# A change to a kernel

A Trainium2 kernel in raw Bass. Each change is traced through the code before it is run; then its result is given, and at the end why.

## The inputs

From the reference program:

~~~python
D_MODEL = 1024
BATCH = 1
SEQ = 256
DEPTH = 2
N_EVEN = (DEPTH + 1) // 2
N_ODD = DEPTH // 2
D_A = D_MODEL // 2
A_CONV = 3
D_B = D_MODEL // 2
POOL_WINDOWS = (2, 4, 8, 16)
POOL_GROUPS = len(POOL_WINDOWS)
POOL_GC = D_B // POOL_GROUPS
EV_IN = 3 * D_A + D_B
EV_MIX = D_A + D_B
D_C = D_MODEL // 2
HEAD_DIM = 64
H_C = D_C // HEAD_DIM
Q_BLOCK = 128
D_D = D_MODEL // 2
D_CONV = 31
OD_IN = 3 * D_C + H_C + 2 * D_D
OD_MIX = D_C + D_D
D_FF = int(math.ceil((8 * D_MODEL / 3) / 256) * 256)
ALPHA = (2.0 * DEPTH) ** 0.25
BETA = (8.0 * DEPTH) ** -0.25
LN_EPS = 1e-5
ATTN_HEADS = 8
ATTN_WIDTH = ATTN_HEADS * HEAD_DIM
GLA_HEADS = 4
GLA_DK = 64
GLA_DV = 128
GLA_K_WIDTH = GLA_HEADS * GLA_DK
GLA_V_WIDTH = GLA_HEADS * GLA_DV
GLA_GATE_RANK = 16
GLA_TAU = 16.0
GLA_CHUNK = 64
MIX_WIDTH = ATTN_WIDTH + GLA_V_WIDTH
IN_WIDTH = 3 * ATTN_WIDTH + 2 * GLA_K_WIDTH + 2 * GLA_V_WIDTH + GLA_GATE_RANK
D_FF_2 = -(-8 * D_MODEL // (3 * 256)) * 256
ROPE_THETA = 500000.0
def setup_inputs(seed=0):
    out = dict(first_inputs(seed))
    for name, value in second_inputs(seed + 1).items():
        if name != "x":
            out[name + "_2"] = value
    return out
def setup_inputs(seed=0):
    import zlib
    import numpy as np
    out = dict(_drawn_inputs(seed))
    spreads = {}
    factors = {'od_cn_b': 3.993}
    for name, (base, spread) in spreads.items():
        noise = np.random.default_rng([zlib.crc32(name.encode()), seed]).standard_normal(out[name].shape)
        drawn = base * np.exp(spread * noise) if base else spread * noise
        out[name] = __import__('jax').numpy.asarray(drawn.astype(out[name].dtype))
    for name, factor in factors.items():
        out[name] = (out[name] * factor).astype(out[name].dtype)
    return out
~~~

## The kernel

This version passes the check below. Parts that the changes do not touch are left out, as marked.

~~~python
from contextlib import ExitStack
import concourse.bass as bass
from concourse import mybir
ALU = mybir.AluOpType
ACT = mybir.ActivationFunctionType
AX_X = mybir.AxisListType.X
F32 = mybir.dt.float32
F32R = mybir.dt.float32r
I32 = mybir.dt.int32
P = 128
D = 1024
SEQ = 256
NT = SEQ // P
KD = D // P
CH = 512
# ... lines 16 to 21 left out
ALPHA = (2.0 * DEPTH) ** 0.25
# ... lines 23 to 27 left out
MASKED = -1e30
TAPS = 31
# ... lines 30 to 41 left out
LAYERS = ("even", "odd", "hyb", "hyb")
# ... lines 43 to 51 left out
LEVELS = (128, 64, 32, 16, 8, 4, 2, 1)
C_IDENT = 0
C_ONE = C_IDENT + P
C_CAUSAL = C_ONE + 1
C_DIL = C_CAUSAL + P
C_COS = C_DIL + 3 * P
C_SIN = C_COS + NT * ROPE_HALF
C_LEVEL = C_SIN + NT * ROPE_HALF
C_POOL = C_LEVEL + (len(LEVELS) - 1) * P
C_EYE = C_POOL + len(WINDOWS) * PAD
N_CONST = C_EYE + 32
R_EVCONV, R_PSCALE, R_DW, R_DWB, R_CNG, R_CNB, R_GLAB = 0, 3, 4, 35, 36, 37, 38
N_ROWS = 39
PROW = 16 * 7
PARAMS = 16 * 9
N_W = 12
HALVED = 3
LOOP = 3
MOVE_AFTER = {3: NC - 4, 7: NC - 3, 11: NC - 2, 13: NC - 1}
def shape_constants():
    import numpy as np
    c = np.zeros((P, N_CONST), np.float32)
    i = np.arange(P)
    c[:, C_IDENT:C_IDENT + P] = np.eye(P)
    c[:, C_ONE] = 1.0
    c[:, C_CAUSAL:C_CAUSAL + P] = np.where(i[:, None] >= i[None, :], 0.0, -MASKED)
    def dilated(dist):
        n = sum(((dist >= 0) & (dist <= w) & (dist % d == 0)).astype(np.int64) for w, d in DILATED)
        return np.where(n > 0, -np.log(np.maximum(n, 1)), -MASKED)
    near = i[:, None] - i[None, :]
    c[:, C_DIL:C_DIL + P] = dilated(near)
    c[:, C_DIL + P:C_DIL + 2 * P] = dilated(near + P)
    c[:, C_DIL + 2 * P:C_DIL + 3 * P] = dilated(near)
    inv = np.float32(ROPE_THETA) ** (-(np.arange(ROPE_HALF, dtype=np.float32) * 2.0) / np.float32(2 * ROPE_HALF))
    ang = np.arange(SEQ, dtype=np.float32)[:, None] * inv.astype(np.float32)[None, :]
    for t in range(NT):
# ... lines 88 to 98 left out
def tap_quads(taps):
    import numpy as np
    quads = np.zeros((4 * QUADS, HALF), np.float32)
    quads[:TAPS] = taps
# ... lines 103 to 106 left out
        self.sem, self.per, self.layers = sem, per, layers
    def at(self, layer, i):
        return self.layers.index(layer) * self.per + i + 1
class Chain:
    def __init__(self, eng, sem):
        self.eng, self.sem, self.n = eng, sem, 0
    def step(self, ins):
        self.n += 1
        ins.then_inc(self.sem, 1)
        return self.n
    def settle(self, n=None):
        self.eng.wait_ge(self.sem, self.n if n is None else n)
# ... lines 119 to 124 left out
def blocks_kernel(nc, a, out):
    ctx = ExitStack()
    with ctx:
        top = [1280]
        def place(name, shape, dt, at=None):
            size = 4
            for n in shape[1:]:
                size *= n
            if at is None:
                at = top[0]
                top[0] += (size + 31) // 32 * 32
            return nc.alloc_sbuf_tensor_at(name, list(shape), dt, offset=at), at
        w_hi, _ = place("w_hi", [P, N_W, 2 * CH], F32R)
        w_lo, at_wl = place("w_lo", [P, N_W, 2 * CH], F32R)
        raw, _ = place("raw", [P, N_W, 2 * CH], F32, at_wl)
        x, _ = place("x", [P, NT, D], F32)
        a_hi, at_a = place("a_hi", [P, KD, SEQ], F32R)
        a_lo, _ = place("a_lo", [P, KD, SEQ], F32R)
        h_hi, at_h = place("h_hi", [P, KF, SEQ], F32R)
        h_lo, at_hl = place("h_lo", [P, KF, SEQ], F32R)
        rows, at_rows = place("rows", [P, 3, D], F32)
        nbuf, _ = place("nbuf", [P, D], F32)
        const, _ = place("const", [P, N_CONST], F32)
        pcol, _ = place("pcol", [P, 4, N_ROWS], F32)
        w_up, _ = place("w_up", [2 * RANK, 2, SEQ], F32)
        tiny_hi, _ = place("tiny_hi", [P, KD, GATES], F32R)
        tiny_lo, _ = place("tiny_lo", [P, KD, GATES], F32R)
        low_w, _ = place("low_w", [P, KD, 2, 2, RANK], F32R)
        fbias, _ = place("fbias", [GATES, 1], F32)
        quads, _ = place("quads", [P, 2, QUADS, 4], F32)
        stat, _ = place("stat", [P, 160], F32)
        silu, at_s = place("silu", [P, 2, NT, FC], F32)
        glu, _ = place("glu", [P, 2, NT, FC], F32)
        turned, _ = place("turned", [P, LOOP, 4, 2, NT, 32], F32)
        moved, _ = place("moved", [P, LOOP, 4, 2 * NT, 32], F32)
        assert top[0] <= nc.SBUF_PARTITION_SIZE_BYTES, top[0]
        tiny_raw, _ = place("tiny_raw", [P, KD, TINY_W], F32, at_s)
        prow, _ = place("prow", [N_ROWS, HALF], F32, at_s + 4096)
        squares, _ = place("squares", [P, D], F32, at_s)
        Y_LO = KF - KD
        at_m = at_h + KD * SEQ * 4
        def scratch(name, shape, slot):
            return place(name, shape, F32, int(at_m + 4096 * slot))[0]
        def late(name, shape, byte):
            return place(name, shape, F32, at_a + byte)[0]
        p_qk = scratch("p_qk", [P, NT, D], 0)
        qT, _ = place("qT", [P, 4, SEQ], F32, at_hl + Y_LO * SEQ * 4)
        kT, _ = place("kT", [P, 4, SEQ], F32, at_h)
        p_v = scratch("p_v", [P, NT, CH], 2)
        y_tok = scratch("y_tok", [P, NT, CH], 6)
        N_PROBS = 4
        probs = late("probs", [P, N_PROBS, 3 * P], 0)
        probsT = late("probsT", [P, 2, 3 * P], 6144)
        o_bias, _ = place("o_bias", [P, HEADS, 3 * P], F32, at_rows + 4 * D)
# ... lines 179 to 189 left out
        e_u, _ = place("e_u", [P, 4, PAD + SEQ], F32, at_h)
        e_sA, _ = place("e_sA", [P, 4, PAD + SEQ], F32, at_hl + Y_LO * SEQ * 4)
        e_edge, _ = place("e_edge", [P, 4, PAD], F32, at_hl + (Y_LO + 5) * SEQ * 4)
        PADT = TAPS - 1
# ... lines 194 to 197 left out
        o_pad = scratch("o_pad", [P, 2, PADT + SEQ], 4.125)
# ... lines 199 to 201 left out
        o_acc = (*(scratch(f"o_acc{b}", [P, SEQ], 6.5 + b / 4) for b in range(2)),
# ... lines 203 to 207 left out
        o_f, _ = place("o_f", [GATES, 4, SEQ], F32, at_s)
# ... lines 209 to 213 left out
        g_z, _ = place("g_z", [P, 2, SEQ], F32, at_s)
        g_e, _ = place("g_e", [P, 2, SEQ], F32, at_s + 2048)
        g_b, _ = place("g_b", [P, 2, SEQ], F32, at_s + 4096)
        g_lowT, _ = place("g_lowT", [2 * RANK, SEQ], F32, at_s + 6400)
        g_x = scratch("g_x", [P, 2, 2, SEQ], 6)
        g_att, _ = place("g_att", [P, 2 * GLA_H, P], F32, at_h + 4 * SEQ * 4)
        g_far, _ = place("g_far", [P, GLA_H, P], F32, at_hl + (Y_LO + 4) * SEQ * 4)
# ... lines 221 to 242 left out
        FFN_BUF = (0, 1, 0)
# ... lines 244 to 264 left out
        def sem(name):
            return ctx.enter_context(nc.semaphore(name))
        every = list(range(len(LAYERS)))
        attn = [1, 2, 3]
        hyb = [2, 3]
        def stage(name, per, layers=None):
            return Stage(sem(name), per, every if layers is None else layers)
# ... lines 272 to 280 left out
        h_turned, h_high, h_low = stage("h_turned", NC), stage("h_high", NC), stage("h_low", NC)
        bounds = list(range(NB))
        x_turned, x_high, x_low = (stage(n, 4, bounds) for n in ("x_turned", "x_high", "x_low"))
        acc_read = stage("acc_read", NT, bounds)
        spread = stage("spread", NT, [k for k in bounds if is_ln[k]])
        half_squared, half_gained, squared = (
            stage(n, NT, [k for k in bounds if not is_ln[k]]) for n in ("half_squared", "half_gained", "squared"))
        scaled = stage("scaled", NT, bounds)
        spread2 = stage("spread2", NT, [k for k in bounds if pre[k]])
        scaled2 = stage("scaled2", NT, [k for k in bounds if pre[k]])
        x_sum = stage("x_sum", NT, [k for k in bounds if pre[k]])
        x_ready = stage("x_ready", 2 * NT, bounds)
        act_step, dve_step, pool_step = sem("act_step"), sem("dve_step"), sem("pool_step")
        set_up, tiny_high, params_turned, params_out = sem("set_up"), sem("tiny_high"), sem("params_turned"), sem("params_out")
        tiny_done = sem("tiny_done")
        e_turned, e_act, e_dve = stage("e_turned", 10, [0]), stage("e_act", 4, [0]), stage("e_dve", 4, [0])
        e_pooled, e_high, e_low = stage("e_pooled", 1, [0]), stage("e_high", 6, [0]), stage("e_low", 6, [0])
        o_gated, o_turned, o_padded = stage("o_gated", 3, [1]), stage("o_turned", 3, [1]), stage("o_padded", 1, [1])
        o_fsum, o_fbiased, o_fcum = (stage(n, 1, [1]) for n in ("o_fsum", "o_fbiased", "o_fcum"))
        o_soft = stage("o_soft", 1, [1])
# ... lines 301 to 309 stand in the diff
        logits, lows, weighed = stage("logits", HEADS, attn), stage("lows", HEADS, attn), stage("weighed", HEADS, attn)
        p_turned, attended = stage("p_turned", HEADS, attn), stage("attended", HEADS, attn)
        tile_attended = stage("tile_attended", 1, attn)
        p_even, p_odd_a, p_odd_v = stage("p_even", HEADS // 2, attn), stage("p_odd_a", HEADS // 2, [1]), stage("p_odd_v", HEADS // 2, hyb)
        shared = stage("shared", NT, attn)
        a_spread, a_scaled, a_normed = (stage(n, NT, hyb) for n in ("a_spread", "a_scaled", "a_normed"))
        y_turned, y_high, y_low = stage("y_turned", 4, attn), stage("y_high", 4, attn), stage("y_low", 4, attn)
        l_sum, l_out, z_done, z_out, z_log = (stage(n, 1, hyb) for n in ("l_sum", "l_out", "z_done", "z_out", "z_log"))
        gqk_turned, gqk_out = stage("gqk_turned", 2, hyb), stage("gqk_out", 2, hyb)
        NL = len(LEVELS)
        g_diff, g_exp, g_scaled = (stage(n, NL, hyb) for n in ("g_diff", "g_exp", "g_scaled"))
        g_pair, g_kept = stage("g_pair", NL + 1, hyb), stage("g_kept", NL + 1, hyb)
        g_done, g_spread, g_rooted, g_normed = (stage(n, NT, hyb) for n in ("g_done", "g_spread", "g_rooted", "g_normed"))
        def w_in(l):
            return a["ev_w_in"][0] if l == 0 else a["od_w_in"][0] if l == 1 else a["w_in_2"][l - 2]
# ... lines 325 to 386 left out
        prow_rows = (
            (R_EVCONV, a["ev_conv_w"][0]), (R_PSCALE, a["ev_pool_scale"]), (R_DW, a["od_dw_w"][0]), (R_DWB, a["od_dw_b"]),
# ... lines 389 to 391 left out
        def _(sp):
# ... lines 393 to 421 left out
            for l in every:
                win = w_in(l).rearrange("(k p) n -> k p n", p=P)
                for c, col in enumerate(COLS[l]):
                    for q in range(4):
# ... lines 426 to 430 left out
                        if (l, c, q) == (0, 0, 3):
                            for row, src in prow_rows:
                                sp.dma_start(prow[row:row + src.shape[0], :], src).then_inc(prow_in, 16)
# ... lines 434 to 452 left out
        def _(pe):
# ... lines 454 to 590 left out
            def turn_x(kk, t):
                src = nbuf[:, :] if pre[kk - 1] else x[:, t, :]
                for h in range(2):
                    pe.wait_ge(x_ready.sem, x_ready.at(kk - 1, 2 * t + h))
                    for b in range(4):
                        tr = nc.tensor.transpose(tb[:, h, P * b:P * (b + 1)],
                                                 src[:, CH * h + P * b:CH * h + P * (b + 1)], ident)
                    tr.then_inc(x_turned.sem, 1)
            def turn_blocks(bank, src, col, st):
                for b in range(2):
                    for t in range(NT):
                        tr = nc.tensor.transpose(tb[:, bank, SEQ * b + P * t:SEQ * b + P * (t + 1)],
                                                 src[:, t, col + P * b:col + P * (b + 1)], ident)
                tr.then_inc(st.sem, 1)
            def turn_tile(bank, src, st):
                for b in range(4):
                    tr = nc.tensor.transpose(ps[:, bank, P * b:P * (b + 1)], src[:, P * b:P * (b + 1)], ident)
# ... lines 608 to 666 left out
            def odd_hook(c, q):
                if (c, q) == (0, 2):
                    tiny(1, 2, o_fsum)
                if (c, q) == (2, 0):
                    pe.wait_ge(o_gated.sem, o_gated.at(1, 0))
                    turn_blocks(0, o_d1, 0, o_turned)
                if (c, q) == (2, 1):
                    pe.wait_ge(o_gated.sem, o_gated.at(1, 1))
                    pe.wait_ge(o_fbiased.sem, o_fbiased.at(1, 0))
                    turn_quads(2, 0)
                if (c, q) == (2, 3):
                    pe.wait_ge(o_gated.sem, o_gated.at(1, 2))
                    pe.wait_ge(o_padded.sem, o_padded.at(1, 0))
                    turn_quads(0, 1)
                if (c, q) == (3, 2):
                    pe.wait_ge(o_fbiased.sem, o_fbiased.at(1, 0))
                    pe.wait_ge(a_out, out_at(1, 2, 1))
                    turn_qk(1, 0)
                if (c, q) == (4, 1):
                    pe.wait_ge(a_out, out_at(1, 3, 1))
                    pe.wait_ge(q_out.sem, q_out.at(1, 1))
                    turn_qk(1, 1)
# ... lines 689 to 694 stand in the diff
                turn_conv(1)
                pe.wait_ge(y_low.sem, y_low.at(1, 0))
                out_units(1, range(3), 0)
                pe.wait_ge(y_low.sem, y_low.at(1, 1))
                for t in range(NT):
                    pe.wait_ge(o_normed.sem, o_normed.at(1, t))
                    turn_tile(y_part(1, 2 + t)[2], o_z[:, t, :], y_turned)
                out_units(1, range(3, 4), 0)
                pe.wait_ge(shared.sem, shared.at(1, 1))
                out_units(1, range(1), 1)
                pe.wait_ge(y_low.sem, y_low.at(1, 2))
                out_units(1, range(4, KD), 0)
                out_units(1, range(1, 4), 1)
                pe.wait_ge(y_low.sem, y_low.at(1, 3))
                out_units(1, range(4, KD), 1)
            def turn_conv(t):
                for b in range(4):
                    tr = nc.tensor.transpose(tb[:, 2 + t, P * b:P * (b + 1)], o_acc[b][:, P * t:P * (t + 1)], ident)
                tr.then_inc(o_back.sem, 1)
# ... lines 714 to 832 left out
            def turn_quads(bank, i):
# ... lines 834 to 837 left out
                tr.then_inc(o_turned.sem, 1)
# ... lines 839 to 850 left out
            def attention(l):
                pe.wait_ge(q_out.sem, q_out.at(l, 1))
                pe.wait_ge(k_out.sem, k_out.at(l, 1))
                pair_logits(l, 0)
                pe.wait_ge(a_out, out_at(l, NA[l] - 1, 1))
                tap_quads_of(range(FIRST_QUADS))
                pair_logits(l, 1)
                head_turn(l, 0)
                head_turn(l, 1)
                for j in range(HEADS // 2):
                    tap_quads_of(range(FIRST_QUADS + PAIR_QUADS * j, FIRST_QUADS + PAIR_QUADS * (j + 1)))
                    if j == HEADS // 2 - 1:
                        last_values(l)
                        break
                    head_values(l, 2 * j)
                    if j + 2 < HEADS // 2:
                        pair_logits(l, j + 2)
                    head_values(l, 2 * j + 1)
                    head_turn(l, 2 * j + 2)
                    head_turn(l, 2 * j + 3)
# ... lines 871 to 898 left out
            def turn_y(l, ready, first, tiles=range(NT)):
                src = g_o if ready is g_normed else o_tok if LAYERS[l] == "odd" else y_tok
                for t in tiles:
                    pe.wait_ge(ready.sem, ready.at(l, t))
                    turn_tile(y_part(l, first + t)[2], src[:, t, :], y_turned)
# ... lines 904 to 934 left out
        def _(act):
# ... lines 936 to 959 left out
            def load_rows(k):
# ... lines 961 to 964 left out
                for slot, col, row in norm_rows(k):
                    if (k, slot) != (2, 1):
                        act.dma_start(rows[:, slot, col:col + row.shape[0]], row.partition_broadcast(P)).then_inc(rows_in, 16)
            def boundary(k, t):
                l, ffn = divmod(k, 2)
                def settle(before):
                    if pre[k]:
                        act.wait_ge(spread2.sem, spread2.at(k, before))
                    elif not is_ln[k]:
                        act.wait_ge(squared.sem, squared.at(k, before))
                if t == 1:
                    settle(0)
# ... lines 977 to 995 left out
                if t == 1:
                    settle(1)
# ... lines 998 to 1006 left out
                tile_done(act, t, l, "A", c)
# ... lines 1008 to 1019 left out
            def even_step(c):
                if c == 1:
                    act.wait_ge(params_turned, 1)
                    nc.scalar.activation(pcol[:, :, :], tb[:, 3, 0:4 * N_ROWS].rearrange("p (b r) -> p b r", b=4),
# ... lines 1024 to 1031 left out
            def even_rest():
                for g in range(4):
                    act.wait_ge(e_turned.sem, e_turned.at(0, 6 + g // 2))
                    nc.scalar.activation(h_hi[:, 4 + g, :], tb[:, g // 2, SEQ * (g % 2):SEQ * (g % 2 + 1)], ACT.Copy,
                                         scale=pcol[:, g, R_PSCALE:R_PSCALE + 1]).then_inc(e_high.sem, 1)
# ... lines 1037 to 1045 left out
            def odd_step(c, end):
                if c == 1:
# ... lines 1048 to 1051 left out
                    act.wait_ge(o_turned.sem, o_turned.at(1, 0))
                    act.wait_ge(o_gated.sem, o_gated.at(1, 2))
                    nc.scalar.activation(o_pad[:, :, PADT:], blocks(0), ACT.Copy).then_inc(o_padded.sem, 1)
# ... lines 1055 to 1067 left out
            def log_sigmoid_part(z, z_abs, e, soft, ready, done, l):
                act.wait_ge(ready.sem, ready.at(l, 0))
                chain.step(nc.scalar.activation(z_abs, z, ACT.Abs))
                chain.settle()
                chain.step(nc.scalar.activation(e, z_abs, ACT.Exp, scale=-1.0))
                chain.settle()
                nc.scalar.activation(soft, e, ACT.Ln, bias=1.0).then_inc(done.sem, 1)
            def odd_rest():
                attention(1)
                for slot, col, row in norm_rows(2)[1:]:
                    act.dma_start(rows[:, slot, col:col + row.shape[0]], row.partition_broadcast(P)).then_inc(rows_in, 16)
                for i in range(2):
                    act.wait_ge(o_tapped.sem, o_tapped.at(1, i))
                    nc.scalar.activation(o_acc[2 + i][:, :], acc[:, 1 + 2 * i, 0:SEQ], ACT.Identity,
                                         bias=pcol[:, 2 + i, R_DWB:R_DWB + 1]).then_inc(o_fourth.sem, 1)
                split_y(1, (0, 1))
                feed(U_C[1] + 4)
                for t in range(NT):
                    act.wait_ge(y_turned.sem, y_turned.at(1, 2 + t))
                    for b in range(4):
                        ins = nc.scalar.activation(o_y[:, t, b, :], tb[:, t, P * b:P * (b + 1)], ACT.Silu,
                                                   scale=pcol[:, b, R_CNG:R_CNG + 1], bias=pcol[:, b, R_CNB:R_CNB + 1])
                        if b < 3:
                            chain.step(ins)
                    ins.then_inc(o_silu.sem, 1)
                    chain.settle()
# ... lines 1094 to 1096 left out
            def hyb_step(l, c, end):
                if c == 0:
# ... lines 1099 to 1102 left out
                    for b in range(2):
                        col = 2 * (l - 2) + b
                        ins = nc.scalar.activation(g_z[:, b, :], tb[:, 2, SEQ * b:SEQ * (b + 1)], ACT.Identity,
                                                   bias=pcol[:, col, R_GLAB:R_GLAB + 1])
                        if b == 0:
                            chain.step(ins)
                    ins.then_inc(z_out.sem, 1)
                    chain.settle()
# ... lines 1111 to 1136 left out
            def linear_squares(l, t):
                act.wait_ge(g_done.sem, g_done.at(l, t))
                for h in range(GLA_H):
                    ins = nc.scalar.activation(nbuf[:, CH * t + P * h:CH * t + P * (h + 1)],
                                               acc[:, 1 + 2 * t, GLA_DV * h:GLA_DV * (h + 1)], ACT.Square,
                                               accum_out=g_ssq[:, t, h:h + 1])
                ins.then_inc(g_spread.sem, 1)
# ... lines 1144 to 1147 left out
            def spread_quads(i, bank):
                act.wait_ge(o_turned.sem, o_turned.at(1, 1 + i))
                turned = tb[:, bank:bank + 2, :].rearrange("p k (b n) -> p (k b) n", b=2)
                for j in range(4):
                    rows_j, n = slice(32 * j, 32 * (j + 1)), min(SEQ, XW - PADT + j)
                    nc.scalar.activation(o_x[i][rows_j, :, PADT - j:PADT - j + n], turned[rows_j, :, 0:n],
# ... lines 1154 to 1163 left out
            def weights(l, h):
                at = h % N_PROBS
                act.wait_ge(lows.sem, lows.at(l, h))
                for t, part in enumerate((slice(0, P), slice(P, 3 * P))):
                    ins = nc.scalar.activation(probs[:, at, part], probs[:, at, part], ACT.Exp, scale=-1.0,
                                               bias=low_of[:, at, t:t + 1], accum_out=total[:, t, h:h + 1])
                ins.then_inc(weighed.sem, 1)
            def attention(l):
                for j in range(HEADS // 2):
                    weights(l, 2 * j)
                    weights(l, 2 * j + 1)
                    turned_weights(l, 2 * j)
                    turned_weights(l, 2 * j + 1)
# ... lines 1177 to 1203 left out
            def ffn_split(l, c, r, n):
                act.wait_ge(moved_in[r], n)
                dst = h_hi[:, :, :].rearrange("p (c b) (t a j) -> p c (b t) a j", b=2, t=NT, a=4)[:, c, :, :, :]
                src = moved[:, r, :, :, :].rearrange("p a f j -> p f a j")
                nc.scalar.activation(dst, src, ACT.Copy).then_inc(h_high.sem, 1)
# ... lines 1209 to 1220 left out
            for l in every:
# ... lines 1222 to 1268 left out
                if l == 0:
                    act.dma_start(const[:, P:C_POOL], a["shape_consts"][:, P:C_POOL]).then_inc(const_in, 16)
                    act.dma_start(quads[:, :, :, :].rearrange("p b q g -> p (b q g)"), a["dw_quads"]).then_inc(quads_in, 16)
# ... lines 1272 to 1286 left out
        def _(dve):
# ... lines 1288 to 1313 left out
            def boundary(k, t, first=0, second=0):
# ... lines 1315 to 1321 left out
                if is_ln[k]:
                    for h in range(2):
                        xh = x[:, t, CH * h:CH * (h + 1)]
                        ins = V.scalar_tensor_tensor(xh, xh, ALPHA, acc[:, 2 * t + h, :], ALU.mult, ALU.add)
                        if h == 0:
                            chain.step(ins)
                    ins.then_inc(acc_read.sem, 1)
                    for h in range(2):
                        if h == 0:
                            chain.settle()
# ... lines 1332 to 1334 left out
                    chain.settle()
                    V.bn_aggr(mv[:, t, :], bn[:, t, :, :].rearrange("p h s -> p (h s)")).then_inc(spread.sem, 1)
                    dve.wait_ge(spread.sem, spread.at(k, t))
                    chain.step(V.scalar_tensor_tensor(xt, xt, mv[:, t, 0:1], rows[:, 0, :], ALU.subtract, ALU.mult))
                    chain.settle()
# ... lines 1340 to 1342 left out
                    for h in range(2):
                        part = slice(CH * h, CH * (h + 1))
                        ins = V.scalar_tensor_tensor(xt[:, part], xt[:, part], rstd[:, t:t + 1], rows[:, 1, part], ALU.mult, ALU.add)
                        if not pre[k]:
                            ins.then_inc(x_ready.sem, 1)
                        elif h == 0:
                            chain.step(ins)
                    if pre[k]:
                        chain.settle()
                else:
                    if t == 1 and k + 1 < NB:
                        dve.wait_ge(x_turned.sem, x_turned.at(k + 1, 1))
                    if (k, t) == (NB - 1, 1):
                        V.tensor_tensor(nbuf[:, 0:CH], acc[:, 2 * t, :], rows[:, 0, 0:CH], ALU.mult).then_inc(half_gained.sem, 1)
                        dve.wait_ge(half_gained.sem, half_gained.at(k, t))
                        dve.wait_ge(squared.sem, squared.at(k, t))
                        V.tensor_tensor(nbuf[:, CH:D], acc[:, 2 * t + 1, :], rows[:, 0, CH:D], ALU.mult).then_inc(acc_read.sem, 1)
                    else:
                        V.tensor_tensor(nbuf[:, CH:D], acc[:, 2 * t + 1, :], rows[:, 0, CH:D], ALU.mult).then_inc(half_gained.sem, 1)
                        dve.wait_ge(half_squared.sem, half_squared.at(k, t))
                        V.tensor_tensor(nbuf[:, 0:CH], acc[:, 2 * t, :], rows[:, 0, 0:CH], ALU.mult).then_inc(acc_read.sem, 1)
                    dve.wait_ge(acc_read.sem, acc_read.at(k, t))
                    dve.wait_ge(scaled.sem, scaled.at(k, t))
                    if k == NB - 1:
                        for h in range(2):
                            part = slice(CH * h, CH * (h + 1))
                            V.scalar_tensor_tensor(xt[:, part], nbuf[:, part], rstd[:, t:t + 1], xt[:, part], ALU.mult,
                                                   ALU.add).then_inc(x_ready.sem, 1)
                        dve.wait_ge(x_ready.sem, x_ready.at(k, 2 * t + 1))
                        return
                    ins = V.scalar_tensor_tensor(xt, nbuf[:, :], rstd[:, t:t + 1], xt, ALU.mult, ALU.add)
                if not pre[k]:
                    dve.wait_ge(x_ready.sem, x_ready.at(k, 2 * t + 1))
                else:
                    ins.then_inc(x_sum.sem, 1)
# ... lines 1378 to 1380 left out
                    if t == 0:
                        chain.step(V.tensor_tensor(nbuf[:, :], xt, pre_row(k), ALU.mult))
                        chain.settle()
# ... lines 1384 to 1386 left out
                    for h in range(2):
                        part = slice(CH * h, CH * (h + 1))
                        if t == 0:
                            V.tensor_scalar(nbuf[:, part], nbuf[:, part], rstd2[:, t:t + 1], None, ALU.mult).then_inc(x_ready.sem, 1)
                        else:
                            V.scalar_tensor_tensor(nbuf[:, part], xt[:, part], rstd2[:, t:t + 1], pre_row(k)[:, part], ALU.mult,
                                                   ALU.mult).then_inc(x_ready.sem, 1)
# ... lines 1394 to 1404 left out
            def even_step(c):
                if c == 1:
                    for i in range(2):
                        dve.wait_ge(e_act.sem, e_act.at(0, i))
                        dve.wait_ge(e_turned.sem, e_turned.at(0, 3))
                        V.tensor_tensor(e_m[:, 2 * i:2 * i + 2, :], blocks(2 + i), e_cT[:, 2 * i:2 * i + 2, :], ALU.mult).then_inc(e_dve.sem, 1)
                    dve.wait_ge(e_dve.sem, e_dve.at(0, 1))
                    for tap in range(3):
                        chain.settle()
                        for b in range(4):
                            w = pcol[:, b, R_EVCONV + 2 - tap:R_EVCONV + 3 - tap]
                            if tap == 0:
                                chain.step(V.tensor_scalar(e_y[:, b, :], e_m[:, b, :], w, None, ALU.mult))
                            else:
                                chain.step(V.scalar_tensor_tensor(e_y[:, b, tap:], e_m[:, b, 0:SEQ - tap], w, e_y[:, b, tap:],
                                                                  ALU.mult, ALU.add))
                if c == 2:
# ... lines 1422 to 1424 left out
                    chain.settle()
                    W = PAD + SEQ
                    chain.step(V.tensor_tensor(e_sA[:, :, 1:W], e_u[:, :, 1:W], e_u[:, :, 0:W - 1], ALU.add))
                    chain.settle()
                    chain.step(V.tensor_tensor(e_sB[:, 1:4, 3:W], e_sA[:, 1:4, 3:W], e_sA[:, 1:4, 1:W - 2], ALU.add))
                    chain.settle()
                    chain.step(V.tensor_tensor(e_sA[:, 2:4, 7:W], e_sB[:, 2:4, 7:W], e_sB[:, 2:4, 3:W - 4], ALU.add))
                    chain.settle()
                    chain.step(V.tensor_tensor(e_sB[:, 3, 15:W], e_sA[:, 3, 15:W], e_sA[:, 3, 7:W - 8], ALU.add))
                    chain.settle()
                    dve.wait_ge(const_in, 16 * 2)
                    sums = (e_sA, e_sB, e_sA, e_sB)
                    for g in range(4):
                        chain.step(V.tensor_tensor(e_edge[:, g, :], sums[g][:, g, PAD:2 * PAD],
                                                   const[:, C_POOL + PAD * g:C_POOL + PAD * (g + 1)], ALU.mult))
                        chain.step(V.scalar_tensor_tensor(e_pool[:, g, :], sums[g][:, g, PAD:], 1.0 / WINDOWS[g], e_u[:, g, PAD:],
                                                          ALU.mult, ALU.subtract))
                    chain.settle()
                    V.tensor_tensor(e_pool[:, :, 0:PAD], e_edge[:, :, :], e_u[:, :, PAD:2 * PAD], ALU.subtract).then_inc(e_pooled.sem, 1)
            def even_rest():
                for g in range(4):
                    dve.wait_ge(e_high.sem, e_high.at(0, 1 + 2 * (g // 2)))
                    V.scalar_tensor_tensor(h_lo[:, Y_LO + 4 + g, :], tb[:, g // 2, SEQ * (g % 2):SEQ * (g % 2 + 1)],
                                           pcol[:, g, R_PSCALE:R_PSCALE + 1], h_hi[:, 4 + g, :].bitcast(F32),
                                           ALU.mult, ALU.subtract).then_inc(e_low.sem, 1)
                feed(U_B[0] + 4)
                for i in range(2):
                    dve.wait_ge(e_turned.sem, e_turned.at(0, 8 + i))
                    V.tensor_tensor(e_y[:, 2 * i:2 * i + 2, :], blocks(2 + i), e_y[:, 2 * i:2 * i + 2, :], ALU.mult).then_inc(e_dve.sem, 1)
                for i in range(2):
                    dve.wait_ge(e_high.sem, e_high.at(0, 4 + i))
                    V.tensor_tensor(h_lo[:, Y_LO + 2 * i:Y_LO + 2 * i + 2, :], e_y[:, 2 * i:2 * i + 2, :],
                                    h_hi[:, 2 * i:2 * i + 2, :].bitcast(F32), ALU.subtract).then_inc(e_low.sem, 1)
                feed(U_C[0])
                narrow_low()
                feed(U_C[0] + 2)
            def narrow_low():
                dve.wait_ge(tiny_high, 1)
# ... lines 1463 to 1469 stand in the diff
                    k, b = taps.pop(0)
                    w, src = pcol[:, b, R_DW + k:R_DW + k + 1], o_pad[:, b, k:k + SEQ]
                    if k == 0:
                        ins = V.tensor_scalar(o_acc[b][:, :], src, w, pcol[:, b, R_DWB:R_DWB + 1], ALU.mult, ALU.add)
                    else:
                        chain.settle(tap_step[b])
                        ins = V.scalar_tensor_tensor(o_acc[b][:, :], src, w, o_acc[b][:, :], ALU.mult, ALU.add)
                    if taps:
                        tap_step[b] = chain.step(ins)
                    else:
                        ins.then_inc(o_conv.sem, 1)
            def edges(i):
                dve.wait_ge(o_turned.sem, o_turned.at(1, 2 * i))
                for j in range(4):
                    chain.step(V.memset(o_x[i][32 * j:32 * (j + 1), :, 0:PADT - j], 0.0))
                V.memset(o_x[i][96:P, :, XW - 1:XW], 0.0).then_inc(o_edged.sem, 1)
            def gate(t):
                def done(ins):
                    if t == 0:
                        chain.step(ins)
                    else:
                        ins.then_inc(o_gated.sem, 1)
                done(V.tensor_tensor(o_d1[:, t, 0:2 * P], o_d1[:, t, 0:2 * P], o_d2[:, t, 0:2 * P], ALU.mult))
                for i in range(2):
                    part = slice(P * (2 + i), P * (3 + i))
                    four = [u[:, t, part].rearrange("p (g c) -> p g c", g=4).unsqueeze(2).broadcast_to([P, 4, 4, 32])
                            for u in (o_d1, o_d2)]
                    done(V.tensor_tensor(o_rep[i][:, t, :, :, :], four[0], four[1], ALU.mult))
            def odd_step(c, end):
                if c == 1:
                    dve.wait_ge(quads_in, 16)
                    dve.wait_ge(const_in, 16 * 2)
                    eye = const[:, C_EYE:C_EYE + 32].unsqueeze(1).broadcast_to([P, 4 * QUADS, 32])
                    for i in range(2):
                        V.tensor_tensor(o_w[i][:, :, :, :].rearrange("p q g c -> p (q g) c"), eye,
                                        quads[:, i, :, :].rearrange("p q g -> p (q g)").unsqueeze(2).broadcast_to([P, 4 * QUADS, 32]),
                                        ALU.mult).then_inc(o_built.sem, 1)
                    for t in range(NT):
                        dve.wait_ge(a_out, out_at(1, 1, t))
                        gate(t)
                        feed(end - 4)
                    dve.wait_ge(o_soft.sem, o_soft.at(1, 0))
                    chain.step(V.scalar_tensor_tensor(o_f[:, 0, :], o_f[:, 0, :], 0.0, o_f[:, 3, :], ALU.min, ALU.subtract))
                    chain.settle()
                    dve.wait_ge(const_in, 16 * 3)
                    ones = const[0:GATES, C_ONE:C_ONE + 1].broadcast_to([GATES, SEQ])
# ... lines 1516 to 1536 stand in the diff
                    chain.step(V.tensor_tensor(o_bias[:, :, 2 * P:3 * P], o_bias[:, :, 2 * P:3 * P], causal, ALU.add))
                    edges(1)
                    feed(end)
                if c == 4:
# ... lines 1541 to 1547 stand in the diff
                    chain.step(V.bn_stats(c_bn[:, t, :], tb[:, 2 + t, :]))
                    chain.settle()
                    V.bn_aggr(c_mv[:, t, :], c_bn[:, t, :]).then_inc(o_spread.sem, 1)
                    split_y(1, (0, 1) if t == 0 else ())
                for t in range(NT):
                    dve.wait_ge(o_scaled.sem, o_scaled.at(1, t))
                    dve.wait_ge(o_spread.sem, o_spread.at(1, t))
                    V.tensor_scalar(o_z[:, t, :], tb[:, 2 + t, :], c_mv[:, t, 0:1], c_rstd[:, t:t + 1], ALU.subtract,
                                    ALU.mult).then_inc(o_normed.sem, 1)
                feed(U_C[1] + 2)
                for t in range(NT):
                    dve.wait_ge(y_high.sem, y_high.at(1, 2 + t))
                    tok = slice(P * t, P * (t + 1))
                    V.tensor_tensor(h_lo[:, Y_LO + 4:Y_LO + 8, tok], o_y[:, t, :, :], h_hi[:, 4:8, tok].bitcast(F32),
                                    ALU.subtract).then_inc(y_low.sem, 1)
                feed(U_C[1] + 4)
            def rope(l):
# ... lines 1565 to 1568 left out
                def table(at):
                    return const[:, at:at + NT * ROPE_HALF].rearrange("p (t d) -> p t d", t=NT).unsqueeze(2).broadcast_to(full)
                prod = nbuf[:, :].rearrange("p (i t h d) -> p i t h d", i=4, t=NT, h=2 * HEADS)
                for i, (u, at) in enumerate(((x1, C_COS), (x2, C_SIN), (x2, C_COS), (x1, C_SIN))):
                    chain.step(V.tensor_tensor(prod[:, i], u, table(at), ALU.mult))
                chain.settle()
                chain.step(V.tensor_tensor(x1, prod[:, 0], prod[:, 1], ALU.subtract))
                V.tensor_tensor(x2, prod[:, 2], prod[:, 3], ALU.add).then_inc(roped.sem, 1)
            def hyb_step(l, c, end):
                if c == 1:
# ... lines 1579 to 1581 left out
                    chain.settle()
                    ones = const[:, C_ONE:C_ONE + 1].broadcast_to([P, SEQ])
                    for b in range(2):
                        chain.step(V.tensor_tensor_scan(g_b[:, b, :], ones, g_z[:, b, :], 0.0, ALU.mult, ALU.add))
                    chain.settle()
                if c == 1:
                    chain.step(V.memset(g_att[:, :, :], 0.0))
                    chain.settle()
# ... lines 1590 to 1601 left out
            def output_gate(l, t):
                dve.wait_ge(a_out, out_at(l, 4, t))
                dve.wait_ge(rows_in, rows_at(2 * l))
                chain.step(V.tensor_tensor(g_r[:, t, :], g_r[:, t, :], rows[:, 2, HALF:D], ALU.mult))
            def level_distance(l, n):
                m = LEVELS[n]
                b, z = (level_view(u[:, :, :], m) for u in (g_b, g_z))
                mid = b[:, :, 0, m - 1:m].broadcast_to([P, NT * P // m, m])
# ... lines 1610 to 1613 left out
            def level_factors(l, n):
# ... lines 1615 to 1620 left out
                chain.step(V.tensor_tensor(o[:, :, 1, :], e[:, :, 1, :], q[:, :, 1, :], ALU.mult))
                V.tensor_tensor(o[:, :, 0, :], e[:, :, 0, :], k[:, :, 0, :], ALU.mult).then_inc(g_scaled.sem, 1)
            def keep(l, n):
                dve.wait_ge(g_pair.sem, g_pair.at(l, n))
                for par in range(2):
                    pair = tb[:, par, :]
                    if n == 0:
                        ins = V.copy_predicated(g_att[:, 4 * par:4 * par + 4, :],
                                                ident.bitcast(I32).unsqueeze(1).broadcast_to([P, 4, P]),
                                                pair.rearrange("p (i n) -> p i n", i=4))
                    elif n == 1:
                        ins = V.tensor_copy(g_far[:, 2 * par:2 * par + 2, :], pair[:, 0:2 * P].rearrange("p (i n) -> p i n", i=2))
                    else:
# ... lines 1634 to 1636 left out
                        src = pair[:, 0:2 * P].rearrange("p (i j m) -> p i j m", i=4, m=m)
                        ins = V.copy_predicated(dst, mask.unsqueeze(1).broadcast_to([P, 4, P // (2 * m), m]), src)
                    if par == 0:
                        chain.step(ins)
                ins.then_inc(g_kept.sem, 1)
            def linear_norm(l, t):
                dve.wait_ge(g_rooted.sem, g_rooted.at(l, t))
                for h in range(GLA_H):
                    cols = slice(GLA_DV * h, GLA_DV * (h + 1))
                    ins = V.scalar_tensor_tensor(g_o[:, t, cols], acc[:, 1 + 2 * t, cols], g_rstd[:, t, h:h + 1], g_r[:, t, cols],
                                                 ALU.mult, ALU.mult)
                    if h < GLA_H - 1:
                        chain.step(ins)
                ins.then_inc(g_normed.sem, 1)
            def hyb_rest(l):
# ... lines 1652 to 1654 left out
                for t in range(NT):
                    dve.wait_ge(a_scaled.sem, a_scaled.at(l, t))
                    V.scalar_tensor_tensor(y_tok[:, t, :], y_tok[:, t, :], a_rstd[:, t:t + 1], rows[:, 2, 0:HALF], ALU.mult,
                                           ALU.mult).then_inc(a_normed.sem, 1)
# ... lines 1659 to 1664 left out
            def head_lows(l, h):
# ... lines 1666 to 1669 left out
                for t, part in enumerate((slice(0, P), slice(P, 3 * P))):
                    bias = o_bias[:, h, part] if LAYERS[l] == "odd" else const[:, C_DIL + part.start:C_DIL + part.stop]
                    ins = V.tensor_tensor_reduce(probs[:, at, part], tb[:, h % 2, part], bias, 1.0, -3.0 * MASKED, ALU.add, ALU.min,
                                                 low_of[:, at, t:t + 1])
                    if t == 0:
                        chain.step(ins)
                ins.then_inc(lows.sem, 1)
            def attention(l, beside):
                tile_done(dve, 1, l, "A", NA[l] - 1)
                for j in range(HEADS // 2):
                    head_lows(l, 2 * j)
                    head_lows(l, 2 * j + 1)
                    beside(j)
            def two_mixers(l):
                tile_done(dve, 1, l, "A", NA[l] - 1)
# ... lines 1685 to 1700 left out
            def share(l, ahead=None):
                dve.wait_ge(weighed.sem, weighed.at(l, HEADS - 1))
                chain.step(V.reciprocal(share_of[:, :, :], total[:, :, :]))
                chain.settle()
                tok = o_tok if LAYERS[l] == "odd" else y_tok
                for t in range(NT):
# ... lines 1707 to 1709 left out
                    V.tensor_tensor(heads(tok[:, t, :], HEADS), heads(acc[:, 2 * t, :], HEADS),
                                    share_of[:, t, :].unsqueeze(2).broadcast_to([P, HEADS, HD]), ALU.mult).then_inc(shared.sem, 1)
# ... lines 1712 to 1718 left out
            def glu_part(l, c, r, t):
# ... lines 1720 to 1722 left out
                V.tensor_tensor(glu[:, FFN_BUF[r], t, :], silu[:, FFN_BUF[r], t, :], ps[:, FFN_BANK[r][t], FC:2 * FC],
                                ALU.mult).then_inc(glu_done, 1)
            def glu_turn(l, c, r, t):
                dve.wait_ge(glu_done, glu_at(l, c, t))
                ins = V.transpose(turned[:, r, :, :, t, :].rearrange("p q b j -> p b q j"), glu[:, FFN_BUF[r], t, :])
                if t:
                    ins.then_inc(h_turned.sem, 1)
            def ffn_split(l, c, r):
# ... lines 1731 to 1733 left out
                src = moved[:, r, :, :, :].rearrange("p a f j -> p f a j")
                V.tensor_tensor(lo, src, hi.bitcast(F32), ALU.subtract).then_inc(h_low.sem, 1)
# ... lines 1736 to 1798 left out
        def _(pool):
# ... lines 1800 to 1804 left out
            for l, col in ((1, OD_F), (2, HY_LOW), (3, HY_LOW)):
                c0, w = TINY[l]
                src = w_in(l)[:, col:col + w].rearrange("(k p) n -> p k n", p=P)
                for k in (slice(0, KD // 2), slice(KD // 2, KD)):
                    if sent:
                        pool.wait_ge(params_in, 16 * sent)
                    nc.gpsimd.dma_start(tiny_raw[:, k, c0:c0 + w], src[:, k, :]).then_inc(params_in, 16)
# ... lines 1812 to 1816 left out
            def root(dst, src, scale, eps, st, n):
                chain.step(nc.gpsimd.tensor_scalar(dst, src, scale, eps, ALU.mult, ALU.add))
                chain.settle()
                nc.gpsimd.tensor_tensor(dst, dst, minus_half[:, 0:n], ALU.pow).then_inc(st.sem, 1)
            def boundary(k):
                for t in range(NT):
                    one = slice(t, t + 1)
                    if is_ln[k]:
                        pool.wait_ge(spread.sem, spread.at(k, t))
                        root(rstd[:, one], mv[:, t, 1:2], 1.0, LN_EPS, scaled, 1)
                    else:
                        pool.wait_ge(squared.sem, squared.at(k, t))
                        chain.step(nc.gpsimd.tensor_scalar(rstd[:, one], ssq[:, t, 0:1], ssq[:, t, 1:2], RMS_EPS, ALU.add, ALU.add))
                        chain.settle()
                        nc.gpsimd.tensor_tensor(rstd[:, one], rstd[:, one], minus_half[:, 0:1], ALU.pow).then_inc(scaled.sem, 1)
# ... lines 1832 to 1839 stand in the diff
                if LAYERS[l] == "hyb":
                    for t in range(NT):
                        pool.wait_ge(g_spread.sem, g_spread.at(l, t))
                        root(g_rstd[:, t, :], g_ssq[:, t, :], 1.0 / GLA_DV, RMS_EPS, g_rooted, GLA_H)
                    for t in range(NT):
                        pool.wait_ge(a_spread.sem, a_spread.at(l, t))
                        root(a_rstd[:, t:t + 1], a_ssq[:, t:t + 1], 1.0 / HALF, RMS_EPS, a_scaled, 1)
                boundary(2 * l)
                boundary(2 * l + 1)
INPUTS = (
    "x", "ev_w_in", "ev_conv_w", "ev_pool_w", "ev_pool_scale", "ev_w_out", "od_w_in", "od_forget_b", "od_dw_w",
    "od_dw_b", "od_cn_g", "od_cn_b", "od_w_out", "ln_mix_g", "ln_mix_b", "ln_ffn_g", "ln_ffn_b", "ffn_w_in",
    "ffn_w_out", "mix_pre_norm_2", "mix_post_norm_2", "ffn_pre_norm_2", "ffn_post_norm_2", "w_in_2",
    "gla_w_gate_up_2", "gla_b_gate_2", "gla_out_norm_2", "attn_out_norm_2", "w_out_2", "w_gate_2", "w_up_2",
    "w_down_2",
# ... lines 1855 to 1868 left out
~~~

## The check

Each version is built for the chip and then run in the instruction-level simulator with its race detector on. The run must end, and the outputs must be finite and agree with the reference within bounds. A version can fail by a data race, a semaphore race, a deadlock, NaN or inf, wrong values, a read of memory that it has not written, or a refusal by the build. The simulator fills memory that was never written with NaN and refuses most reads of bytes that still belong to an earlier tile.

## Change 1, to the kernel above

~~~diff
--- before.py
+++ after.py
@@ -301,9 +301,9 @@
         cum_kept, cum_spread = sem("cum_kept"), sem("cum_spread")
         o_built, o_edged, o_quad = stage("o_built", 2, [1]), stage("o_edged", 2, [1]), stage("o_quad", 8, [1])
         o_tapped, o_fourth = stage("o_tapped", 2, [1]), stage("o_fourth", 2, [1])
-        quads_in = sem("quads_in")
+        quads_in, o_edge_set = sem("quads_in"), sem("o_edge_set")
         moved_in = [sem(f"moved_in{r}") for r in range(LOOP)]
-        o_conv, o_back, o_spread, o_scaled = stage("o_conv", 1, [1]), stage("o_back", NT, [1]), stage("o_spread", NT, [1]), stage("o_scaled", NT, [1])
+        o_conv, o_conv2, o_back, o_spread, o_scaled = stage("o_conv", 1, [1]), stage("o_conv2", 1, [1]), stage("o_back", NT, [1]), stage("o_spread", NT, [1]), stage("o_scaled", NT, [1])
         o_normed, o_silu = stage("o_normed", NT, [1]), stage("o_silu", NT, [1])
         roped = stage("roped", 1, hyb)
         qk_turned, q_out, k_out = stage("qk_turned", 4, attn), stage("q_out", 2, attn), stage("k_out", 2, attn)
@@ -689,6 +689,7 @@
             def odd_rest():
                 attention(1)
                 pe.wait_ge(o_conv.sem, o_conv.at(1, 0))
+                pe.wait_ge(o_conv2.sem, o_conv2.at(1, 0))
                 pe.wait_ge(o_fourth.sem, o_fourth.at(1, 1))
                 turn_conv(0)
                 turn_y(1, shared, 0)
@@ -1463,7 +1464,7 @@
                 V.tensor_tensor(low_w[:, :, :, 1, :], tiny_raw[:, :, GATES:].rearrange("p k (l r) -> p k l r", l=2),
                                 low_w[:, :, :, 0, :].bitcast(F32), ALU.subtract)
                 V.tensor_tensor(tiny_lo[:, :, :], tiny_raw[:, :, 0:GATES], tiny_hi[:, :, :].bitcast(F32), ALU.subtract).then_inc(tiny_done, 1)
-            taps = [(k, b) for k in range(TAPS) for b in range(2)]
+            taps = [(k, 0) for k in range(TAPS)]
             tap_step = {}
             def convolve(n):
                 for _ in range(min(n, len(taps))):
@@ -1516,21 +1517,21 @@
                     V.tensor_tensor_scan(o_f[:, 1, :], ones, o_f[:, 0, :], 0.0, ALU.mult, ALU.add).then_inc(o_fcum.sem, 1)
                     dve.wait_ge(o_turned.sem, o_turned.at(1, 0))
                     dve.wait_ge(o_gated.sem, o_gated.at(1, 2))
-                    chain.step(V.memset(o_pad[:, :, 0:PADT], 0.0))
-                    chain.settle()
+                    V.memset(o_pad[:, :, 0:PADT], 0.0).then_inc(o_edge_set, 1)
+                    dve.wait_ge(o_edge_set, 1)
                     edges(0)
                     dve.wait_ge(o_padded.sem, o_padded.at(1, 0))
                     dve.wait_ge(o_turned.sem, o_turned.at(1, 1))
-                    convolve(12)
+                    convolve(6)
                     for _ in range(4):
                         feed(fed[0] + 1)
-                        convolve(2)
+                        convolve(1)
                 if c == 2:
                     for _ in range(4):
-                        convolve(3)
+                        convolve(2)
                         feed(fed[0] + 1)
                 if c == 3:
-                    convolve(4)
+                    convolve(2)
                     dve.wait_ge(cum_spread, 16)
                     causal = const[:, C_CAUSAL:C_CAUSAL + P].unsqueeze(1).broadcast_to([P, HEADS, P])
                     chain.step(V.tensor_tensor(o_bias[:, :, 0:P], o_bias[:, :, P:2 * P], causal, ALU.add))
@@ -1541,7 +1542,7 @@
                     feed(end)
                     chain.settle()
             def odd_rest():
-                attention(1, lambda j: convolve(7))
+                attention(1, lambda j: convolve(3))
                 share(1)
                 for t in range(NT):
                     dve.wait_ge(o_back.sem, o_back.at(1, t))
@@ -1832,8 +1833,23 @@
                     if pre[k]:
                         pool.wait_ge(spread2.sem, spread2.at(k, t))
                         root(rstd2[:, one], ssq2[:, one], 1.0 / D, RMS_EPS, scaled2, 1)
+            def convolve():
+                pool.wait_ge(o_padded.sem, o_padded.at(1, 0))
+                pool.wait_ge(o_edge_set, 1)
+                for k in range(TAPS):
+                    w, src = pcol[:, 1, R_DW + k:R_DW + k + 1], o_pad[:, 1, k:k + SEQ]
+                    if k == 0:
+                        ins = nc.gpsimd.tensor_scalar(o_acc[1][:, :], src, w, pcol[:, 1, R_DWB:R_DWB + 1], ALU.mult, ALU.add)
+                    else:
+                        chain.settle()
+                        ins = nc.gpsimd.scalar_tensor_tensor(o_acc[1][:, :], src, w, o_acc[1][:, :], ALU.mult, ALU.add)
+                    if k < TAPS - 1:
+                        chain.step(ins)
+                    else:
+                        ins.then_inc(o_conv2.sem, 1)
             for l in every:
                 if LAYERS[l] == "odd":
+                    convolve()
                     for t in range(NT):
                         pool.wait_ge(o_spread.sem, o_spread.at(l, t))
                         root(c_rstd[:, t:t + 1], c_mv[:, t, 1:2], 1.0, LN_EPS, o_scaled, 1)
~~~

### Trace

**Step 1. The hunks in order.**
- Semaphore declarations: adds plain semaphore `o_edge_set` and stage `o_conv2` (1 per layer, layer 1 only).
- PE `odd_rest`: adds a wait on `o_conv2.at(1, 0)` = 1 before `turn_conv(0)`.
- DVE `taps`: 62 (k, b) pairs become 31 pairs with b = 0.
- DVE `odd_step`, c == 1: the `o_pad` memset increments `o_edge_set` instead of the chain. The convolve counts become 6, 4×1, 4×2, 2.
- DVE `odd_rest`: 7 taps per head pair become 3.
- Pool: new `convolve()` of 31 instructions over `o_pad[:, 1, ...]` and `pcol[:, 1, ...]` into `o_acc[1]`, called before the layer-1 `o_spread` waits.

**Step 2. Semaphore targets.** `Stage.at` gives `layers.index(1) * 1 + 0 + 1` = 1 for `o_conv2`, and one increment is printed, on Pool's k = 30. `o_edge_set` gets one increment from one memset. DVE and Pool both wait for 1. No other increment can meet either wait, and neither is cleared in printed lines.

**Step 3. Does DVE exhaust its taps?** c == 1 runs 6 + 4×1 = 10. c == 2 adds 4×2 = 8, so 18. c == 3 adds 2, so 20. `attention` adds 3 at j = 0, 1, 2, giving 29, and `min(3, 2)` = 2 at j = 3, giving 31. On the final pop `taps` is empty, so `ins.then_inc(o_conv.sem, 1)` runs. PE's wait for `o_conv` is met. For k = 1, `chain.settle(tap_step[0])` waits for k = 0, and likewise up to k = 30. The accumulation into `o_acc[0]` is ordered.

**Step 4. The removed `chain.settle()` after the memset.** Which earlier steps did it also cover? Gate's t = 0 steps and the `o_f` step precede the earlier `chain.step(... o_f ...)` and its `chain.settle()`, so they are already settled. The scan increments `o_fcum`, not the chain. The memset itself is covered by `dve.wait_ge(o_edge_set, 1)`. Nothing is lost.

**Step 5. Pool's arithmetic.** k = 0 is `tensor_scalar(src, w, bias, mult, add)` with two F32 pointer scalars in `pcol`; k = 1 waits for k = 0 and adds in place; k = 15 has slice 15:271; k = 30 has 30:286, and `o_pad` is PADT + SEQ = 286 wide. All operands are SBUF, so the ban on GpSimd touching PSUM is not reached. The Trainium skill does not say whether Pool takes a `scalar_tensor_tensor`; this remains a small build risk. The values match the former b = 1 chain.

**Step 6. Pool's reads.** `o_pad[:, 1, PADT:]` is written by ACT with `.then_inc(o_padded.sem, 1)`, which Pool awaits. The left edge is the DVE memset, which Pool awaits through `o_edge_set`. `pcol` is written by ACT in layer 0, and ACT itself reads it as a scale in `even_rest` before the layer-1 copy that increments `o_padded`. DVE also uses it in layer 0 before the memset. The exact `params_out` waits are left out, but the printed order offers no new hole.

**Step 7. Pool's write of `o_acc[1]`.** It is `scratch("o_acc1", [P, SEQ], 6.75)`: 1024 bytes at `at_m` + 27648. Which guards did DVE have before writing these bytes? Two: `dve.wait_ge(o_padded.sem, o_padded.at(1, 0))` and `dve.wait_ge(o_turned.sem, o_turned.at(1, 1))`. Pool has the first and `o_edge_set`, but not the second.

Does either Pool wait imply `o_turned.at(1, 1)` = 2? The memset waits only for `o_turned.at(1, 0)` = 1 and `o_gated.at(1, 2)`. ACT's `o_pad` copy waits for the same two. The second `o_turned` increment is `turn_quads(2, 0)`, issued by PE at hook (2, 1), after `turn_blocks(0, o_d1, 0, o_turned)` at (2, 0). PE may still lie between these hooks when Pool starts. There is no path from that transpose to Pool's first write.

**Step 8. What did the second wait protect?** The DVE convolution reads `o_pad` and `pcol`, neither produced by `turn_quads`, and writes only `o_acc`. So the data it reads gives no reason for the wait; a write over something the transpose still reads does.

The sources of `turn_quads` are evidently `o_rep[i]`, which `gate` writes as `[:, t, :, :, :]` with 4×4×32 F32 per t: 2×512×4 = 4096 bytes, one slot each. The placement of `o_rep` is left out. The neighbouring guards fit scratch reuse: `o_pad` at slot 4.125 is written only after `o_gated.at(1, 2)`, the last gate read; `edges(0)` awaits `o_turned` 0 and `edges(1)` awaits `o_turned` 2.

By that pattern `o_acc[0]` and `o_acc[1]`, at 6.5 to 7.0, lie on `o_rep[0]` in slot 6. Slot 7 begins at `at_h` + 36864, the `Y_LO` rows, so slot 6 is exactly the last free 4096 bytes before them.

**Step 9. Could that overlap be harmless?** If `o_rep[0]` covers bytes 6.0 to 7.0, slot 6.75 to 7.0 is the last quarter of it, its t = 1 half. DVE's gate writes there are ordered before Pool, since the memset follows `o_gated.at(1, 2)`. PE's transposes of these bytes are not. The Trainium skill's overview says the engines run in parallel and synchronise only through semaphores, so a Pool write against a PE read is unordered here whichever runs first in simulated time. The first Pool instruction, k = 0, already makes the conflicting write.

**Step 10. The remaining places.** PE reads `o_acc[1]` in `turn_conv` after `o_conv2`, and Pool completes all 31 taps before `o_spread`, which DVE raises after PE's `turn_conv`. No cycle: Pool's two waits are raised by ACT and DVE without needing Pool in layer 1, and Pool's earlier `boundary(0)` and `boundary(1)` precede them as in layer order. DVE writes only `o_acc[0]` now and keeps its own `o_turned` wait.

**Step 11. Weighing.** The counts, taps, edges and reads close. What stays open is Pool's first write to `o_acc[1]`, which lost the `o_turned.at(1, 1)` guard that its DVE form had. The placement of `o_rep` is unprinted, so the overlap rests on inference from slot 6.5 to 7.0 and from a wait with no other printed use. A data race between Pool's k = 0 write and PE's `turn_quads(2, 0)` read is the likely first failure; refusal of the Pool instruction is a lesser possibility.

Verdict before the run: it fails with a data race (chance of passing: 24 in 100).

### Result

The version was refused by the build.

~~~text
ValueError: I-11416: Engine Pool is invalid for TensorScalarPtr instruction. Must be DVE. A scalar_tensor_tensor runs only on the Vector engine (DVE), and the compiler refuses the program. Use nc.vector.scalar_tensor_tensor
  line 1882, in kernel: blocks_kernel(nc, aps, out)
  line 1799, in blocks_kernel: @block.gpsimd
  line 1852, in _: convolve()
  line 1845, in convolve: ins = nc.gpsimd.scalar_tensor_tensor(o_acc[1][:, :], src, w, o_acc[1][:, :], ALU.mult, ALU.add)
~~~

## Trying a fix

I-11416 refuses Pool's `nc.gpsimd.scalar_tensor_tensor`, which runs only on DVE. Step 5 raised this only as a small risk. The added tap loop emits it first at k = 1; the k = 0 `tensor_scalar` had already been emitted. Taps 1 to 30 need a product and a sum as two Pool instructions, with a settle between and 1024 bytes for the product. `turned` suits: its printed uses belong to the feed-forward part. The move to Pool also dropped two orderings. The `o_turned.at(1, 1)` wait of steps 7 to 9 is restored. DVE's `share`, formerly behind both accumulations, could overwrite `o_pad` under Pool if the left-out `o_tok` lies there, so it now waits for `o_conv2`.

~~~diff
--- before.py
+++ after.py
@@ -1544,4 +1544,5 @@
             def odd_rest():
                 attention(1, lambda j: convolve(3))
+                dve.wait_ge(o_conv2.sem, o_conv2.at(1, 0))
                 share(1)
                 for t in range(NT):
@@ -1837,4 +1838,6 @@
                 pool.wait_ge(o_padded.sem, o_padded.at(1, 0))
                 pool.wait_ge(o_edge_set, 1)
+                pool.wait_ge(o_turned.sem, o_turned.at(1, 1))
+                prod = turned[:, 0, 0:2, :, :, :].rearrange("p q b t j -> p (q b t j)")
                 for k in range(TAPS):
                     w, src = pcol[:, 1, R_DW + k:R_DW + k + 1], o_pad[:, 1, k:k + SEQ]
@@ -1843,5 +1846,7 @@
                     else:
                         chain.settle()
-                        ins = nc.gpsimd.scalar_tensor_tensor(o_acc[1][:, :], src, w, o_acc[1][:, :], ALU.mult, ALU.add)
+                        chain.step(nc.gpsimd.tensor_scalar(prod, src, w, None, ALU.mult))
+                        chain.settle()
+                        ins = nc.gpsimd.tensor_tensor(o_acc[1][:, :], prod, o_acc[1][:, :], ALU.add)
                     if k < TAPS - 1:
                         chain.step(ins)
~~~

Pool already runs `tensor_scalar` with a pointer scalar in `boundary` and `tensor_tensor` in `root`, so the build should accept both. The settles order each product before its sum and each sum before the next product. `turned` gives 2 × 2 × 2 × 32 = 256 floats and takes no new space. Pool's waits need nothing from Pool in layer 1, so no cycle appears. A left-out alias of `turned` or a missing parameter wait remains the main risk. Chance of passing: 82 in 100.

The patched version passed the check.

The run confirms that the build accepts the product and sum on Pool and that the values stay within bounds; the patched version was not run on a chip. The refusal is cured. The new DVE wait was not tested alone. The restored wait rests on the left-out place of `o_rep`. The DVE wait rests on a guess at the left-out place of `o_tok`, may order more than needed, and gives up the overlap of `share` with Pool's taps.

## Why change 1 failed

The engine decides the case, not the operands: a fused multiply and add of this form belongs to the Vector engine, and the build's message is the source of that rule. Before the change the b = 1 taps were issued through `V` inside DVE's `convolve`, so the same operation was legal there.

On a chip. The build refuses this version, so no program exists and nothing reaches a chip.

The trace in hindsight. Step 5 went wrong. It reached the deciding line, treated the lack of a known rule as near permission and left "a small build risk"; step 11 then ranked that below an inferred race. The printed code gave a hint: every other printed `scalar_tensor_tensor` is issued through `V`, while the printed Pool arithmetic uses only `tensor_scalar` and `tensor_tensor`. The hint is not the rule, which comes from the message. A refusal by the build also comes before any race.

The race of steps 7 to 9 was never put to a run. The missing wait was a real observation, and the patched version restores it, but no run shows a race in the failing version or that the wait is needed. Step 10 did not ask whether a later DVE write, such as that of `share`, could reach `o_pad` while Pool still reads it, so step 11 closed the reads too soon; the place of `o_tok` is not printed.

To carry over. When arithmetic moves from the Vector engine to Pool, check each instruction kind on its new engine first: `scalar_tensor_tensor` is refused on Pool, while the patched version's `tensor_scalar` and `tensor_tensor` were accepted there. Then carry over the waits that guarded the old engine's first write, and look for later writes that came behind the moved arithmetic in the old engine's program order.
